# A change to a kernel

A Trainium2 kernel in raw Bass. Each change is traced through the code before it is run; then its result is given, and at the end why.

## The inputs

From the reference program:

~~~python
D_MODEL = 1024
BATCH = 1
SEQ = 256
DEPTH = 1
DEC_BATCH = 1
DEC_SEQ = 2048
PAST_LEN = 256
GRID_W = 64
CONV_DIM = 512
CONV_WIDTH = 31
N_HEADS = 8
QK_NOPE = 64
QK_ROPE = 32
V_DIM = 64
Q_LORA = 256
KV_LORA = 128
N_EXPERTS = 16
EXPERT_FF = 512
EC_FACTOR = 2
ROPE_BASE = 10000.0
Q_BLOCK = 128
EPS = 1e-6
IN_SIZES = (2 * CONV_DIM, Q_LORA, KV_LORA, QK_ROPE, 2 * D_MODEL)
IN_COLS = sum(IN_SIZES)
IN_SPLITS = tuple(int(s) for s in np.cumsum(IN_SIZES)[:-1])
kernel_name = 'hybrid_conformer_mla_ec_moe_diffusion_step'
~~~

The reference program's inputs, by name, type and shape:

~~~text
x_prompt: float32 [1, 256, 1024]
x_sample: float32 [1, 2048, 1024]
cache_ckv: float32 [1, 1, 256, 128]
cache_kpe: float32 [1, 1, 256, 32]
c: float32 [1, 1024]
c_ctx: float32 [1024]
w_ada: float32 [1, 1024, 6144]
b_ada: float32 [1, 6144]
norm1: float32 [1, 1024]
w_in: float32 [1, 1024, 3488]
conv_dw: float32 [1, 31, 512]
conv_dw_b: float32 [1, 512]
conv_ln_g: float32 [1, 512]
conv_ln_b: float32 [1, 512]
w_conv_out: float32 [1, 512, 1024]
q_norm: float32 [1, 256]
w_qb: float32 [1, 256, 768]
kv_norm: float32 [1, 128]
w_kvb: float32 [1, 128, 1024]
w_o_mla: float32 [1, 512, 1024]
w_out: float32 [1, 1024, 1024]
norm2: float32 [1, 1024]
w_router: float32 [1, 1024, 16]
w_e_gate: float32 [1, 16, 1024, 512]
w_e_up: float32 [1, 16, 1024, 512]
w_e_down: float32 [1, 16, 512, 1024]
final_norm: float32 [1024]
~~~

## The kernel

This version passes the check below. Parts that the changes do not touch are left out, as marked.

~~~python
from contextlib import ExitStack
import numpy as np
import concourse.bass as bass
from concourse import mybir
F32 = mybir.dt.float32
F32R = mybir.dt.float32r
BF16 = mybir.dt.bfloat16
U32 = mybir.dt.uint32
ACT = mybir.ActivationFunctionType
ALU = mybir.AluOpType
AX = mybir.AxisListType
P = 128
D = 1024
KD = D // P
S = 2048
PR = 256
T = S + PR
PAST = 256
KEYS = PAST + T
BLK = 512
NB = S // BLK
BLOCKS = [(b * BLK, BLK) for b in range(NB)] + [(S, PR)]
CONV = 512
CT = CONV // P
# ... lines 25 to 30 left out
E = 16
FF = 512
CAP = 2 * S // E
CAPP = 2 * PR // E
LIST = 64
EPS = 1e-6
# ... lines 37 to 43 left out
def wait(eng, sem, value):
    if not isinstance(value, int) or value > 0:
        eng.wait_ge(sem, value)
# ... lines 47 to 51 left out
class Scope:
    def __init__(self, nc, ctx, tag):
        self.nc, self.ctx, self.tag, self.numbers = nc, ctx, tag, []
        ctx.callback(self.zero_sems)
    def sb(self, name, shape, dt=F32):
        return self.ctx.enter_context(self.nc.sbuf_tensor(f"{self.tag}_{name}", shape, dt))
    def ps(self, name, shape):
        return self.ctx.enter_context(self.nc.psum_tensor(f"{self.tag}_{name}", shape, F32))
    def sem(self, name):
        sem = self.ctx.enter_context(self.nc.semaphore(f"{self.tag}_{name}"))
        self.numbers.append(sem.num)
        return sem
    def sems(self, name, n):
        return [self.sem(f"{name}{k}") for k in range(n)]
    def zero_sems(self):
# ... lines 67 to 72 left out
        with self.nc.Block() as block:
            @block.gpsimd
            def _(pool):
                for run in runs:
                    pool.sem_clear(range(run[0], run[-1] + 1))
def front_phase(nc, t, hT_hi, hT_lo, w_first, ident, silu, kept):
    AU = 16
    NBL = len(BLOCKS)
# ... lines 81 to 93 left out
    with ExitStack() as ctx:
        p = Scope(nc, ctx, "fr")
        raw = p.sb("raw", [P, KD, P])
# ... lines 97 to 105 left out
        sumsq, meansq, root, rstd = (p.sb(n, [P, 2, 2]) for n in ("sumsq", "meansq", "root", "rstd"))
# ... lines 107 to 125 left out
        sq_done, ms_done, root_done, rstd_done, z_done = (
            p.sem(n) for n in ("sq_done", "ms_done", "root_done", "rstd_done", "z_done"))
        tp_done, aff_a, aff_d, xhi_done, xlo_done = (p.sem(n) for n in ("tp_done", "aff_a", "aff_d", "xhi_done", "xlo_done"))
        hi_done, lo_done, tile_done = p.sem("hi_done"), p.sem("lo_done"), p.sem("tile_done")
        o_done, out_done, a_done, b_done = (p.sem(n) for n in ("o_done", "out_done", "a_done", "b_done"))
# ... lines 131 to 136 left out
        with nc.Block() as block:
            @block.sync
            def _(sp):
# ... lines 140 to 168 left out
            def _(pool):
# ... lines 170 to 196 left out
            def _(act):
# ... lines 198 to 201 left out
                def squares(q):
                    for u in range(2):
                        i = 2 * q + u
                        act.wait_ge(x_ld[i % 4], 16 * (i // 4) + 16)
                        wait(act, sq_done, i)
                        act.activation(junk, x[:, i % 4], ACT.Square, accum_out=sumsq[:, q % 2, u:u + 1]).then_inc(sq_done, 1)
                    act.wait_ge(ms_done, q + 1)
                    act.activation(root[:, q % 2], meansq[:, q % 2], ACT.Sqrt).then_inc(root_done, 1)
# ... lines 210 to 284 left out
            def _(pe):
# ... lines 286 to 379 left out
            def _(dve):
# ... lines 381 to 483 left out
def latents_phase(nc, t, V, ident, raw, room, other, wc_hi, wc_lo):
    NBL = len(BLOCKS)
    RING, PO, SA, SD = 2, 5, 4, 2
    TILES = [n // P for _, n in BLOCKS]
# ... lines 488 to 500 left out
    with ExitStack() as ctx:
# ... lines 502 to 517 left out
        root, rstd = p.sb("root", [P, NBL, 2, 4]), p.sb("rstd", [P, NBL, 2, 4])
# ... lines 519 to 525 left out
        const_done, sq_done, csum_done, root_done = (p.sem(n) for n in ("const_done", "sq_done", "csum_done", "root_done"))
        rstd_done, diag_done, bc_done, norm_done = (p.sem(n) for n in ("rstd_done", "diag_done", "bc_done", "norm_done"))
# ... lines 528 to 532 left out
        with nc.Block() as block:
            @block.sync
            def _(sp):
# ... lines 536 to 595 left out
            def _(act):
                def squares(b):
                    n = BLOCKS[b][1]
                    act.wait_ge(lat_ld[b % RING], 16 * (b // RING) + 16)
                    wait(act, csum_done, b)
                    act.activation(sq[:, :, 0:n], lat[:, b % RING, :, 0:n], ACT.Square).then_inc(sq_done, 1)
# ... lines 602 to 651 left out
            def _(pe):
# ... lines 653 to 664 left out
                def spread(b):
                    n = BLOCKS[b][1]
                    wait(pe, norm_done, 3 * b)
                    for x, kind in enumerate((1, 0)):
                        pe.wait_ge(diag_done, 8 * b + TILES[b] * (x + 1))
# ... lines 670 to 723 left out
            def _(pool):
                pool.memset(ones, 1.0).then_inc(const_done, 1)
                pool.memset(eps[:], EPS).then_inc(const_done, 1)
# ... lines 727 to 748 left out
            def _(dve):
                def scales(b):
                    dve.wait_ge(root_done, 2 * b + 2)
                    dve.reciprocal(rstd[:, b, :, 0:TILES[b]], root[:, b, :, 0:TILES[b]]).then_inc(rstd_done, 1)
                    dve.wait_ge(rstd_done, b + 1)
# ... lines 754 to 770 left out
                def rotate(b, i):
# ... lines 772 to 775 left out
                    if b == NB:
# ... lines 777 to 779 left out
                        dve.sem_inc(turned_done, 1)
# ... lines 781 to 807 left out
def attention_phase(nc, t, V, ident, raw, c_ld, room, other, wc_hi, wc_lo, wo_hi, wo_lo, banks, mixed, norm, eps,
                    q_lo1, k_lo1, c_hi, c_lo, sq, inv, inv_ld, norm_ld, o_st):
    NS = 9
    STEPS = [(h, b, c) for h in range(H) for b in range(NB + 1) for c in range(NS if b < NB else 1)]
# ... lines 812 to 821 left out
    def block_of(g):
        h, b, _ = STEPS[g]
# ... lines 824 to 833 left out
    for g in range(G):
        ADDS.append(ADDS[-1] + joins(g))
# ... lines 836 to 838 left out
    for g in range(G):
        UNITS.append(UNITS[-1] + halves_of(g))
# ... lines 841 to 847 left out
    BANK, BEFORE, LAST_IN = {}, {}, {}
    for at, entry in enumerate(RING):
        BANK[entry] = at % (MXB + SCB) if at < 3 * (MXB + SCB) else at % MXB
        BEFORE[entry] = LAST_IN.get(BANK[entry])
# ... lines 852 to 854 left out
        return [block_of(i) for i in (g - 2, g - 1) if i >= 0 and is_last(i)]
    def adds_over(g):
# ... lines 857 to 862 stand in the diff
        k_lo = [room[0:HQ, 2 * T + KEYS:2 * T + 2 * KEYS], k_lo1[0:HQ]]
        wraw = p.sb("wraw", [P, D])
        sums, inverse = p.sb("sums", [P, T // P]), p.sb("inverse", [P, T // P])
        divisor = p.sb("divisor", [P, 256])
        raw_k, raw_q = raw[0:HQ, 0:KEYS], raw[0:HQ, KEYS:KEYS + T]
# ... lines 868 to 871 left out
        c0, root, mean_w = raw[:, 0:2 * D].rearrange("p (k n) -> p k n", k=CT), raw[:, 4 * D:4 * D + BLK], raw[:, 4 * D + BLK:4 * D + BLK + P]
        rstd = wraw[:, 0:BLK]
# ... lines 874 to 886 left out
        first_ld = p.sems("first_ld", PIECES)
# ... lines 888 to 911 left out
        with nc.Block() as block:
            @block.sync
            def _(sp):
# ... lines 915 to 931 left out
                def store(j):
# ... lines 933 to 935 left out
                    for half in range(2):
                        at, rows = tok + half * n // 2, half * DV
                        sp.dma_start(t["o"][h * DV:(h + 1) * DV, at:at + n // 2], o[rows:rows + DV, j % 2, 0:n // 2]
                                     ).then_inc(o_st[j % 2], 16)
                        if h < H - 1:
                            sp.dma_start(t["sums"][h:h + 1, at:at + n // 2], o[rows:rows + 1, j % 2, 256:256 + n // 2]
                                         ).then_inc(o_st[j % 2], 16)
                def load_sums(h):
                    for s in range(2):
                        sp.wait_ge(o_st[s], stored(s, BH * h + BH - 1))
# ... lines 946 to 949 left out
                def load_conv():
                    sp.wait_ge(lo_piece, PIECES * (H - 1))
                    sp.wait_ge(kpe_lo, 1)
                    for s in range(2):
                        sp.dma_start(raw[:, s * 2 * D:(s + 1) * 2 * D].rearrange("p (k n) -> p k n", k=CT),
                                     t["conv"][:, s * BLK:(s + 1) * BLK].rearrange("(k p) n -> p k n", p=P)).then_inc(c_ld[s], 16)
                    sp.dma_start(norm[:], t["conv_norm"]).then_inc(norm_ld, 16)
                def load_inverse():
                    sp.wait_ge(inv_st, 16 * (H - 1))
                    sp.wait_ge(pv_mm, PER * (H - 1))
                    for h in range(H - 1):
                        sp.dma_start(inv[h % 2 * DV:h % 2 * DV + DV, h // 2, :],
                                     t["inverse"][h, 0:BLK].partition_broadcast(DV)).then_inc(inv_ld, 16)
# ... lines 963 to 981 left out
            def _(act):
                def split(h, r, rows=slice(0, NOPE)):
# ... lines 984 to 989 left out
                    src, hi, _ = piece(h % 2, r, rows)
                    act.activation(hi, src, ACT.Copy).then_inc(hi_piece, 1)
                def take_out(j):
# ... lines 993 to 995 left out
                    wait(act, o_st[j % 2], 64 * (j // 2))
# ... lines 997 to 1001 left out
                for g, (h, b, c) in enumerate(STEPS):
# ... lines 1003 to 1024 left out
                    if h == H - 1 and l in (TAIL + 3, TAIL + 4):
                        for k in ((0, 1), (2, 3))[l - TAIL - 3]:
                            act.wait_ge(c_cent, k + 1)
                            act.activation(sq[:, k], c0[:, k], ACT.Square).then_inc(c_sq, 1)
                    if h == H - 1 and l == TAIL + 7:
                        act.wait_ge(var_mm, 1)
                        act.wait_ge(conv_const, 2)
                        act.activation(root, var, ACT.Sqrt, bias=eps[:]).then_inc(c_root, 1)
                act.wait_ge(norm_ld, 16)
                for k in range(CT):
                    act.wait_ge(c_norm, k + 1)
                    act.activation(c0[:, k], c0[:, k], ACT.Silu, bias=norm[:, 1, k:k + 1]).then_inc(c_silu, 1)
# ... lines 1037 to 1039 left out
            def _(pool):
# ... lines 1041 to 1087 left out
            def _(pe):
# ... lines 1089 to 1204 left out
            def _(dve):
# ... lines 1206 to 1246 left out
                def invert(h):
                    dve.wait_ge(sums_ld, 16 * h + 16)
                    wait(dve, inv_st, 16 * h)
                    dve.reciprocal(inverse[:], sums[:]).then_inc(inv_done, 1)
                def divide(j):
# ... lines 1252 to 1254 left out
                    dve.reciprocal(divisor[:], acc[:, j % 2, 256:512]).then_inc(div_done, 1)
                    dve.wait_ge(div_done, j - first + 1)
                    before = [i for i in range(j) if i % 2 == j % 2]
                    wait(dve, o_st[j % 2], sum(64 if i < first else 32 for i in before))
# ... lines 1259 to 1269 left out
                def normed():
                    dve.wait_ge(c_root, 1)
                    dve.wait_ge(w_lo_done, len(SPLITS))
                    dve.reciprocal(rstd, root).then_inc(c_rstd, 1)
                    dve.wait_ge(norm_ld, 16)
                    dve.wait_ge(c_rstd, 1)
                    for k in range(CT):
                        dve.scalar_tensor_tensor(out=c0[:, k], in0=c0[:, k], scalar=norm[:, 0, k:k + 1], in1=rstd,
                                                 op0=ALU.mult, op1=ALU.mult).then_inc(c_norm, 1)
# ... lines 1279 to 1284 left out
                for g in range(0, G, 2):
# ... lines 1286 to 1315 left out
                    if g == G - PER + TAIL + 8:
                        normed()
# ... lines 1318 to 1323 left out
def mix_phase(nc, t, raw, c_ld, m_ld, wc_hi, wc_lo, wo_hi, wo_lo, w1_hi, w1_lo, banks, mixed, norm, eps,
              c_hi, c_lo, sq, inv, o, pm, inv_ld, o_st):
    M = D // P
    NBL = len(BLOCKS)
# ... lines 1328 to 1333 stand in the diff
        root, rstd = raw[:, 4 * D:4 * D + BLK], p.sb("rstd", [P, BLK])
        w1_raw = p.sb("w1_raw", [P, D])
        mean_w = raw[:, 4 * D + BLK:4 * D + BLK + P]
        parts, mean, var = banks[:, 0:RING], banks[:, RING], banks[:, RING + 1]
        o_ld, w1_ld = p.sem("o_ld"), p.sem("w1_ld")
        g_ld, mix_st = p.sems("g_ld", GRING), p.sems("mix_st", MRING)
        first_scaled, first_low = p.sem("first_scaled"), p.sem("first_low")
        w1_hi_done, w1_lo_done = p.sem("w1_hi_done"), p.sem("w1_lo_done")
        csum_done, mean_mm, cent_done, sq_done, sqsum_done, var_mm = (
            p.sem(n) for n in ("csum_done", "mean_mm", "cent_done", "sq_done", "sqsum_done", "var_mm"))
        root_done, rstd_done, y_done, silu_done = (p.sem(n) for n in ("root_done", "rstd_done", "y_done", "silu_done"))
# ... lines 1345 to 1363 left out
        with nc.Block() as block:
            @block.sync
            def _(sp):
                def load_c(b):
                    tok, n = BLOCKS[b]
                    wait(sp, c_lo_done, CT * (b - 2))
                    sp.dma_start(c[:, b % 2, :, 0:n], t["conv"][:, tok:tok + n].rearrange("(k p) n -> p k n", p=P)
                                 ).then_inc(c_ld[b % 2], 16)
                def load_o(b):
# ... lines 1373 to 1378 left out
                    for h in range(H - 1 if b else 0):
                        sp.dma_start(inv[h % 2 * DV:h % 2 * DV + DV, h // 2, 0:n],
                                     t["inverse"][h, tok:tok + n].partition_broadcast(DV)).then_inc(inv_ld, 16)
# ... lines 1382 to 1389 left out
                def load_mixed():
# ... lines 1391 to 1393 left out
                    sp.dma_start(raw[:, 2 * D:4 * D].rearrange("p (k n) -> p k n", k=KD),
# ... lines 1395 to 1398 left out
                for s in range(2):
                    sp.wait_ge(o_st[s], stored(s, (NB + 1) * H - 1))
# ... lines 1401 to 1423 left out
            def _(pool):
# ... lines 1425 to 1430 left out
                def scale(b):
                    n = BLOCKS[b][1]
                    pool.wait_ge(o_ld, 16 * b + 16)
                    pool.wait_ge(inv_ld, 16 * (H - 1) * (b + 1))
# ... lines 1435 to 1442 left out
                def conv_sums(b):
                    pool.wait_ge(c_ld[b % 2], 16 * (b // 2) + 16)
# ... lines 1445 to 1448 left out
                for b in range(NBL):
                    low(b, o, o_hi, o_lo, o_hi_done, CT * b, o_lo_done, 2 * M * b)
                    if b + 1 < NBL:
                        pool.wait_ge(sq_done, CT * b + CT)
# ... lines 1453 to 1461 left out
            def _(act):
# ... lines 1463 to 1468 left out
                def squares(b):
                    n = BLOCKS[b][1]
                    wait(act, var_mm, b - 1)
                    for k in range(CT):
                        act.wait_ge(cent_done, CT * (b - 1) + k + 1)
                        act.activation(sq[:, k, 0:n], c[:, b % 2, k, 0:n], ACT.Square).then_inc(sq_done, 1)
                def deviation(b):
                    n = BLOCKS[b][1]
                    act.wait_ge(var_mm, b)
                    wait(act, rstd_done, b - 1)
                    act.activation(root[:, 0:n], var[:, 0:n], ACT.Sqrt, bias=eps[:]).then_inc(root_done, 1)
# ... lines 1480 to 1502 left out
            def _(dve):
# ... lines 1504 to 1518 left out
                def first_o():
                    dve.wait_ge(o_ld, 16)
                    dve.wait_ge(inv_ld, 16 * (H - 1))
# ... lines 1522 to 1536 left out
                def normed(b):
                    n = BLOCKS[b][1]
                    dve.wait_ge(rstd_done, b)
                    dve.wait_ge(sq_done, CT * b)
                    for k in range(CT):
                        dve.scalar_tensor_tensor(out=c[:, b % 2, k, 0:n], in0=c[:, b % 2, k, 0:n], scalar=norm[:, 0, k:k + 1],
                                                 in1=rstd[:, 0:n], op0=ALU.mult, op1=ALU.mult).then_inc(y_done, 1)
# ... lines 1544 to 1556 left out
            def _(pe):
# ... lines 1558 to 1591 left out
def out_phase(nc, t, tab, pos, ident, raw, m_ld, w1_hi, w1_lo, gu_ld):
# ... lines 1593 to 1596 left out
    with ExitStack() as ctx:
# ... lines 1598 to 1607 left out
        norm = h[:, 0]
# ... lines 1609 to 1612 left out
        sumsq, meansq, root, rstd = (p.sb(n, [P, 2]) for n in ("sumsq", "meansq", "root", "rstd"))
# ... lines 1614 to 1630 left out
        sq_done, ms_done, root_done, rstd_done = (p.sem(n) for n in ("sq_done", "ms_done", "root_done", "rstd_done"))
# ... lines 1632 to 1639 left out
        over = k.sb("over", [P, QUARTERS, LIST])
# ... lines 1641 to 1645 left out
        same, before, ones = k.sb("same", [P, P]), k.sb("before", [P, P]), k.sb("ones", [P, P])
# ... lines 1647 to 1681 left out
        with nc.Block() as block:
            @block.sync
            def _(sp):
# ... lines 1685 to 1748 left out
            def _(act):
# ... lines 1750 to 1770 left out
                def squares(j, i, u):
                    act.wait_ge(x2_done, j + 1)
                    wait(act, tp_done, j - 1)
                    wait(act, h_st[u], 16 * i)
                    act.activation(h[:, u], y[:, u], ACT.Square, accum_out=sumsq[:, u:u + 1]).then_inc(sq_done, 1)
                    act.wait_ge(ms_done, j + 1)
                    act.activation(root[:, u:u + 1], meansq[:, u:u + 1], ACT.Sqrt).then_inc(root_done, 1)
# ... lines 1778 to 1819 left out
            def _(pool):
# ... lines 1821 to 1839 left out
            def _(dve):
# ... lines 1841 to 1863 left out
                def normed(j, u, s):
                    dve.wait_ge(sq_done, j + 1)
                    dve.tensor_scalar(meansq[:, u:u + 1], sumsq[:, u:u + 1], 1.0 / D, EPS, ALU.mult, ALU.add).then_inc(ms_done, 1)
                    dve.wait_ge(root_done, j + 1)
                    dve.reciprocal(rstd[:, u:u + 1], root[:, u:u + 1]).then_inc(rstd_done, 1)
                    dve.wait_ge(rstd_done, j + 1)
                    dve.scalar_tensor_tensor(out=h[:, u], in0=y[:, u], scalar=rstd[:, u:u + 1], in1=gain[:, s],
                                             op0=ALU.mult, op1=ALU.mult).then_inc(scaled, 1)
# ... lines 1872 to 1960 left out
                for r in range(ROUNDS):
# ... lines 1962 to 1984 left out
                    dve.tensor_scalar(reach[:], total, float(CAP), None, ALU.is_ge, ALU.add, accum_out=digit[:]).then_inc(digit_done, 1)
# ... lines 1986 to 2036 left out
            def _(pe):
# ... lines 2038 to 2109 left out
                for r in range(ROUNDS):
# ... lines 2111 to 2118 left out
                    if r == 12:
                        pe.wait_ge(hT_done, 2 * PAIRS)
                        pe.wait_ge(atp_done, 9)
                        pe.transpose(tbank[0:CAPP, 0], atpf[:], ident[0:E, 0:E])
# ... lines 2123 to 2136 left out
                pe.matmul(off_sum, same[:], cum[:], start=False, stop=True, skip_group_check=True).then_inc(sums_done, 1)
                pe.wait_ge(tail, 20)
                pe.wait_ge(gated, 2 * PAIRS)
# ... lines 2140 to 2147 stand in the diff
    SL = ((0, P), (P, P), (CAP, CAPP))
    with ExitStack() as ctx:
        p = Scope(nc, ctx, "moe")
        raw_gu = raw[:, 0:4 * D].rearrange("p (s g k n) -> p s g k n", s=2, g=2, k=KD)
        raw_d = p.sb("raw_d", [P, M, D])
# ... lines 2153 to 2158 left out
        yo, yo3 = p.sb("yo", [P, 2, D]), p.sb("yo3", [P, QD])
        gate, gate3 = p.sb("gate", [P, D]), p.sb("gate3", [P, QD])
        idx_g, idx_s = p.sb("idx_g", [P, 2, 4], U32), p.sb("idx_s", [P, 2, 4], U32)
        val_s = p.sb("val_s", [P, 2, 4])
        bank = [p.ps("g", [P, BLK]), p.ps("u", [P, BLK])]
        py, y3 = p.ps("py", [P, 2, D]), p.ps("y3", [P, QD])
        turn_bank = [bank[0][:], bank[1][:]] + [py[:, i, n * BLK:(n + 1) * BLK] for i in range(2) for n in range(2)]
        def turned_in(e, i, half):
            return turn_bank[2 * i + half] if isinstance(e, int) and e == 0 else turn_bank[half]
        gate_ld = p.sem("gate_ld")
        d_ld = p.sems("d_ld", M)
        ghi_done, glo_done, dhi_done, dlo_done = (p.sem(n) for n in ("ghi_done", "glo_done", "dhi_done", "dlo_done"))
        pick_done, pick_s_done, xg_ld, y_st = p.sem("pick_done"), p.sem("pick_s_done"), p.sems("xg_ld", 3), p.sems("y_st", 3)
        tp_done, xhi_done, xlo_done = p.sem("tp_done"), p.sem("xhi_done"), p.sem("xlo_done")
        g_mm, u_mm, d_mm = p.sem("g_mm"), p.sem("u_mm"), p.sem("d_mm")
        silu_done, hid_done, hhi_done, hlo_done, y_done = (
            p.sem(n) for n in ("silu_done", "hid_done", "hhi_done", "hlo_done", "y_done"))
        may_issue = p.sem("may_issue")
# ... lines 2177 to 2186 stand in the diff
            p.sem(n) for n in ("z_done", "zsq_done", "zsum_done", "zms_done", "zroot_done", "zrstd_done", "out_done"))
        tab_ld = p.sems("tab_ld", 5)
        def wait_tab(eng, e):
            if isinstance(e, int) and e < 4:
# ... lines 2191 to 2203 left out
        with nc.Block() as block:
            @block.sync
            def _(sp):
                def load_gates():
                    sp.dma_start(gate[:], t["mod"][0, 5 * D:6 * D].partition_broadcast(P)).then_inc(gate_ld, 16)
                    for g in range(4):
                        sp.dma_start(gate3[g * CAPP:(g + 1) * CAPP, :],
                                     t["mod"][1, 5 * D + g * QD:5 * D + (g + 1) * QD].partition_broadcast(CAPP)).then_inc(gate_ld, 16)
                def load(e, u, first, last):
                    for m in range(M):
# ... lines 2214 to 2216 left out
                        if not (first and m < 2):
                            sp.wait_ge(glo_done, q - 1)
                            sp.dma_start(raw_gu[:, m % 2], t["w_gate_up"][bass.ds(q, 1)].rearrange("o p g k n -> (o p) g k n")
                                         ).then_inc(gu_ld[m % 2], 16)
                        if first and m == 0:
                            for i in range(3):
                                sp.wait_ge(xg_ld[i], 16)
# ... lines 2224 to 2241 stand in the diff
                    pool.wait_ge(pick_done, e + 1)
                    pool.sem_inc(may_issue, 1)
                    for i, (_, n) in enumerate(SL):
                        pool.indirect_dma_start(xg[0:n, i], None, t["h2"], bass.IndirectOffsetOnAxis(ap=idx_g[0:n, u, i:i + 1], axis=0)
                                                ).then_inc(xg_ld[i], 16)
                def scatter(e, u):
# ... lines 2248 to 2253 stand in the diff
                                                yo[:, i], None, compute_op=ALU.add).then_inc(y_st[i], 16)
                    pool.indirect_dma_start(t["x2"].rearrange("t (g n) -> (t g) n", g=4),
                                            bass.IndirectOffsetOnAxis(ap=idx_s[:, u, 3:4], axis=0),
                                            yo3[:], None, compute_op=ALU.add).then_inc(y_st[2], 16)
                def split_gu(q, slot):
                    pool.wait_ge(ghi_done, q + 1)
                    pool.tensor_tensor(gu_lo[:, slot], raw_gu[:, slot], gu_hi[:, slot].bitcast(F32), ALU.subtract
                                       ).then_inc(glo_done, 1)
                def look_up(e):
                    for i in range(2):
                        pool.indirect_dma_start(tab[:, e, i], None, t["ranked"],
                                                bass.IndirectOffsetOnAxis(ap=pos[:, i, e:e + 1], axis=0)
                                                ).then_inc(tab_ld[min(e, 4)], 16)
                def gather_rows():
                    for i in range(3):
                        pool.wait_ge(y_st[i], 16 * (E - 1))
                    pool.wait_ge(tp_done, 6 * E)
                    pool.wait_ge(pick_s_done, 2 * E)
                    pool.sem_inc(may_issue, 1)
                    for i in range(2):
                        pool.indirect_dma_start(xg[:, i], None, t["x2"], bass.IndirectOffsetOnAxis(ap=idx_s[:, 1, i:i + 1], axis=0)
# ... lines 2275 to 2280 stand in the diff
                pool.wait_ge(glo_done, 1)
                split_gu(1, 1)
                look_up(2)
                look_up(3)
                def expert(e, u, first, last):
                    for m in range(M):
                        if m == 0 and not last:
                            pool.wait_ge(tp_done, 6 * e + 6)
                            gather(e + 1, 1 - u)
                        if not (last and m == M - 1) and not (first and m == 0):
# ... lines 2291 to 2308 stand in the diff
                                            ).then_inc(row_st[i], 16)
                pool.indirect_dma_start(t["y"].rearrange("t (g n) -> (t g) n", g=4),
                                        bass.IndirectOffsetOnAxis(ap=idx_s[:, 1, 3:4], axis=0), yo3[:], None
# ... lines 2312 to 2315 left out
            def _(act):
# ... lines 2317 to 2320 left out
                def x_hi_part(e, i, half, u):
                    n = SL[i][1]
# ... lines 2323 to 2336 stand in the diff
                    for half in range(2):
                        x_hi_part(0, i, half, 0)
                def expert(e, u, first, last):
                    for m in range(M):
                        q, slot = M * e + m, m % 2
                        if not (last and m == M - 1) and not (first and m == 0):
                            split_gu(q + 1, (m + 1) % 2, 2 * e + (m + 1) // 2)
                        act.wait_ge(d_ld[m], 16 * e + 16)
                        if not (first and m < 2):
# ... lines 2346 to 2353 stand in the diff
                        act.wait_ge(hid_done, q + 1)
                        act.activation(h_hi[:, slot], hid[:, slot, 0:CAP], ACT.Copy).then_inc(hhi_done, 1)
# ... lines 2356 to 2375 stand in the diff
                    wait_tab(dve, e)
                    for i in range(3):
                        wait(dve, xg_ld[i], 16 * (e - 1))
                    dve.tensor_copy(idx_g[:, u], tab[:, bass.ds(e, 1), :, 0].bitcast(U32).rearrange("p o i -> p (o i)")
                                    ).then_inc(pick_done, 1)
                def pick_s(e, u):
                    dve.wait_ge(gate_ld, 80)
                    for i in range(3):
                        wait(dve, y_st[i], 16 * (e - 1))
                    for dst, c, dt in ((idx_s, 0, U32), (val_s, 1, F32)):
                        dve.tensor_copy(dst[:, u], tab[:, bass.ds(e, 1), :, c].bitcast(dt).rearrange("p o i -> p (o i)")
                                        ).then_inc(pick_s_done, 1)
                def x_lo_part(e, i, half, u):
                    at0, n = SL[i]
# ... lines 2390 to 2393 left out
                def scale_y(e, u):
                    dve.wait_ge(d_mm, M * e + M)
                    dve.wait_ge(pick_s_done, 2 * e + 2)
                    for i in range(2):
                        wait(dve, y_st[i], 16 * e)
                        dve.scalar_tensor_tensor(out=yo[:, i], in0=py[:, i], scalar=val_s[:, u, i:i + 1], in1=gate[:],
                                                 op0=ALU.mult, op1=ALU.mult).then_inc(y_done, 1)
# ... lines 2401 to 2416 stand in the diff
                for i in range(3):
                    for half in range(2):
                        x_lo_part(0, i, half, 0)
                def expert(e, u, first, last):
                    for m in range(M):
                        q, slot = M * e + m, m % 2
                        if m == 0 and not last:
                            pick(e + 1, 1 - u)
                        if m == 1:
                            pick_s(e, u)
                        dve.wait_ge(dhi_done, q + 1)
# ... lines 2428 to 2436 stand in the diff
                            dve.wait_ge(hhi_done, q - 1)
                            dve.wait_ge(hlo_done, q - 1)
                            dve.wait_ge(d_mm, q - 1)
# ... lines 2440 to 2443 left out
                        if m == 0 and not first:
                            scale_y(e - 1, 1 - u)
# ... lines 2446 to 2454 stand in the diff
                    dve.wait_ge(row_ld[i], 16)
# ... lines 2456 to 2463 stand in the diff
                dve.tensor_scalar(mean_l[:, 2:3], bank[0][:, 0:1], 1.0 / D, EPS, ALU.mult, ALU.add).then_inc(zms_done, 1)
                dve.wait_ge(zroot_done, 1)
                dve.reciprocal(rstd_l[:], root_l[:]).then_inc(zrstd_done, 1)
                dve.wait_ge(zrstd_done, 1)
                for i in range(2):
                    dve.scalar_tensor_tensor(out=yo[:, i], in0=yo[:, i], scalar=rstd_l[:, i:i + 1], in1=norm[:],
# ... lines 2470 to 2477 stand in the diff
                    n = SL[i][1]
                    for k in range(4):
# ... lines 2480 to 2490 left out
                def down_prompt(slot, piece):
                    for g in range(4):
                        mm = pe.matmul(y3[g * CAPP:(g + 1) * CAPP, :], hid[:, slot, CAP:TOK], raw_d[:, piece, g * QD:(g + 1) * QD],
                                       start=(piece == 0), stop=(piece == M - 1), skip_group_check=True)
                    mm.then_inc(d_mm, 1)
# ... lines 2496 to 2505 left out
                def expert(e, u, first, last):
                    for m in range(M):
                        q, slot = M * e + m, m % 2
                        pe.wait_ge(glo_done, q + 1)
                        for g in range(2):
                            if m == 0:
                                pe.wait_ge(xlo_done, 6 * e + 6)
                            elif m > 1 and not last:
# ... lines 2514 to 2521 left out
                        if m > 0 and not last:
# ... lines 2523 to 2532 left out
                        if m > 0 and not last:
# ... lines 2534 to 2543 left out
                pe.wait_ge(norm_ld, 16 * 6)
                pe.wait_ge(silu_done, M * E)
                pe.wait_ge(zsq_done, 3)
                pe.matmul(bank[0][:, 0:1], qsame[:], sum_l[:, 2:3], start=True, stop=True).then_inc(zsum_done, 1)
def program(nc, t, upto=99):
    with ExitStack() as ctx:
# ... lines 2550 to 2560 left out
        raw = ctx.enter_context(nc.sbuf_tensor("raw", [P, KEYS + T], F32))
        gu_ld = [ctx.enter_context(nc.semaphore(f"gu_ld{k}")) for k in range(2)]
        with ExitStack() as hold:
            c_ld, m_ld = ([hold.enter_context(nc.semaphore(f"{name}{k}")) for k in range(2)] for name in ("c_ld", "m_ld"))
            other = hold.enter_context(nc.sbuf_tensor("other", [P, 2 * KEYS], F32R))
            w1_hi, w1_lo = (other[:, i * W1 * D:(i + 1) * W1 * D].rearrange("p (k d) -> p k d", d=D) for i in range(2))
            with ExitStack() as split:
# ... lines 2568 to 2575 left out
                inv_ld, norm_ld = (split.enter_context(nc.semaphore(name)) for name in ("inv_ld", "norm_ld"))
                o_st = [split.enter_context(nc.semaphore(f"o_st{k}")) for k in range(2)]
# ... lines 2578 to 2580 left out
                norm = split.enter_context(nc.sbuf_tensor("norm", [P, 2, CT], F32))
# ... lines 2582 to 2673 left out
    for k, shape in SCRATCH.items():
        t[k] = nc.dram_tensor(f"{k}_scratch", shape, F32, kind="Internal").ap()
    for k, shape in OUTS.items():
# ... lines 2677 to 2689 left out
~~~

## The check

Each version is built for the chip and then run in the instruction-level simulator with its race detector on. The run must end, and the outputs must be finite and agree with the reference within bounds. A version can fail by a data race, a semaphore race, a deadlock, NaN or inf, wrong values, a read of memory that it has not written, or a refusal by the build. The simulator fills memory that was never written with NaN and refuses most reads of bytes that still belong to an earlier tile.

## Change 1, to the kernel above

~~~diff
--- before.py
+++ after.py
@@ -857,6 +857,7 @@
         return ADDS[g + 1] if joins(g) else ADDS[g + 2]
     with ExitStack() as ctx:
         p = Scope(nc, ctx, "at")
+        p.numbers.append(norm_ld.num)
         q_hi = [room[0:HQ + 1, 0:T], other[0:HQ + 1, 0:T]]
         q_lo = [room[0:HQ, T:2 * T], q_lo1[0:HQ]]
         k_hi = [room[0:HQ + 1, 2 * T:2 * T + KEYS], other[0:HQ + 1, T:T + KEYS]]
@@ -1328,6 +1329,7 @@
     RING, GRING = 6, 4
     with ExitStack() as ctx:
         p = Scope(nc, ctx, "mx")
+        p.numbers += [sem.num for sem in (*c_ld, *o_st, inv_ld)]
         c = raw[:, 0:4 * D].rearrange("p (s k n) -> p s k n", s=2, k=CT)
         o_hi, o_lo = p.sb("o_hi", [P, CT, BLK], F32R), p.sb("o_lo", [P, CT, BLK], F32R)
         gates = p.sb("gates", [P, GRING, BLK])
@@ -2140,8 +2142,10 @@
                 pe.matmul(offs, ones[:], diag.rearrange("p q n -> p (q n)"), start=True, stop=True).then_inc(sums_done, 1)
 def moe_phase(nc, t, tab, pos, ident, raw, gu_ld):
     U, SAMPLE, TILES = 9, S // P, T // P
-    BEFORE, LATE, LATER = 4, 9, 13
     ORDER = [*range(SAMPLE, TILES), *range(SAMPLE)]
+    DONE_IN = {(E - 2, 3): (0, 1), (E - 1, 0): (2, 3), (E - 1, 1): (4, 5), (E - 1, 2): (6, 7), (E - 1, 3): (8, 9, 10, 11)}
+    AFTER = ((12, 13, 14), (15, 16, 17), (18, 19, 20))
+    LOAD_IN = ((0, 1, 2), (3, 4, 5), (6, 7, 8), range(9, TILES))
     TOK = CAP + CAPP
     QD = D // 4
     M = FF // P
@@ -2177,10 +2181,16 @@
         fx, fsq = p.sb("fx", [P, U, D]), p.sb("fsq", [P, 2, D])
         norm, norm3, qsame = p.sb("norm", [P, D]), p.sb("norm3", [P, QD]), p.sb("qsame", [P, P])
         sumsq, meansq, root, rstd = (p.sb(n, [P, U]) for n in ("sumsq", "meansq", "root", "rstd"))
+        old_rows = [raw[:, 0:D], raw[:, D:2 * D], raw_d[0:CAPP, 0]]
         xq = p.sb("xq", [P, QD])
         sum_l, mean_l, root_l, rstd_l = (p.sb(n, [P, 3]) for n in ("sum_l", "mean_l", "root_l", "rstd_l"))
         norm_ld, fx_ld, f_st, row_ld, row_st = (
             p.sem("norm_ld"), p.sems("fx_ld", U), p.sems("f_st", U), p.sems("row_ld", 3), p.sems("row_st", 3))
+        old_ld, old_st = p.sems("old_ld", 3), p.sems("old_st", 3)
+        def rows_of(n):
+            return fx[:, n % U] if n < TILES else old_rows[n - TILES]
+        def done_in(e, m):
+            return DONE_IN.get((e, m), ()) if isinstance(e, int) else ()
         sq_done, ms_done, root_done, rstd_done, f_done = (
             p.sem(n) for n in ("sq_done", "ms_done", "root_done", "rstd_done", "f_done"))
         z_done, zsq_done, zsum_done, zms_done, zroot_done, zrstd_done, out_done = (
@@ -2224,18 +2234,26 @@
                         if not first:
                             sp.wait_ge(d_mm, q - 3)
                         sp.dma_start(raw_d[:, m], t["w_down"][bass.ds(q * P, P), :]).then_inc(d_ld[m], 16)
+                        if last:
+                            load_tokens(m)
+                def load_norm():
+                    sp.dma_start(norm[:], t["final_norm"].partition_broadcast(P)).then_inc(norm_ld, 16)
+                    for g in range(4):
+                        sp.dma_start(norm3[g * CAPP:(g + 1) * CAPP, :], t["final_norm"][g * QD:(g + 1) * QD].partition_broadcast(CAPP)
+                                     ).then_inc(norm_ld, 16)
+                    sp.dma_start(qsame[:], t["quarter_same"]).then_inc(norm_ld, 16)
+                def load_tokens(m):
+                    if m == 0:
+                        load_norm()
+                    if m in (0, M - 1):
+                        for i in range(3):
+                            sp.wait_ge(y_st[i], 16 * (E - 2 if m == 0 else E - 1))
+                    for n in LOAD_IN[m]:
+                        if n >= U:
+                            sp.wait_ge(f_st[n % U], 16 * (n // U))
+                        j = ORDER[n]
+                        sp.dma_start(fx[:, n % U], t["x2"][j * P:(j + 1) * P, :]).then_inc(fx_ld[n % U], 16)
                 pairs(sp, load)
-                sp.dma_start(norm[:], t["final_norm"].partition_broadcast(P)).then_inc(norm_ld, 16)
-                for g in range(4):
-                    sp.dma_start(norm3[g * CAPP:(g + 1) * CAPP, :], t["final_norm"][g * QD:(g + 1) * QD].partition_broadcast(CAPP)
-                                 ).then_inc(norm_ld, 16)
-                sp.dma_start(qsame[:], t["quarter_same"]).then_inc(norm_ld, 16)
-                for i in range(3):
-                    sp.wait_ge(y_st[i], 16 * (E - 1))
-                for n, j in enumerate(ORDER):
-                    if n >= U:
-                        sp.wait_ge(f_st[n % U], 16 * (n // U))
-                    sp.dma_start(fx[:, n % U], t["x2"][j * P:(j + 1) * P, :]).then_inc(fx_ld[n % U], 16)
             @block.gpsimd
             def _(pool):
                 def gather(e, u):
@@ -2248,6 +2266,9 @@
                     pool.wait_ge(y_done, 3 * e + 3)
                     for i in range(3):
                         wait(pool, y_st[i], 16 * e)
+                    if isinstance(e, int) and e == E - 2:
+                        for n in range(U):
+                            pool.wait_ge(fx_ld[n], 16)
                     pool.sem_inc(may_issue, 1)
                     for i in range(2):
                         pool.indirect_dma_start(t["x2"], bass.IndirectOffsetOnAxis(ap=idx_s[:, u, i:i + 1], axis=0),
@@ -2275,6 +2296,16 @@
                                                 ).then_inc(row_ld[i], 16)
                     pool.indirect_dma_start(xq[:], None, t["x2"].rearrange("t (g n) -> (t g) n", g=4),
                                             bass.IndirectOffsetOnAxis(ap=idx_s[:, 1, 3:4], axis=0)).then_inc(row_ld[2], 16)
+                    pool.wait_ge(glo_done, M * E - 1)
+                    pool.wait_ge(d_mm, M * E - 3)
+                    for i, (_, n) in enumerate(SL):
+                        pool.indirect_dma_start(old_rows[i], None, t["x2"],
+                                                bass.IndirectOffsetOnAxis(ap=idx_s[0:n, 0, i:i + 1], axis=0)).then_inc(old_ld[i], 16)
+                def store_tokens(ns):
+                    for n in ns:
+                        pool.wait_ge(f_done, n + 1)
+                        j = ORDER[n]
+                        pool.dma_start(t["y"][j * P:(j + 1) * P, :], fx[:, n % U]).then_inc(f_st[n % U], 16)
                 look_up(0)
                 look_up(1)
                 gather(0, 0)
@@ -2291,18 +2322,26 @@
                             split_gu(M * e + m + 1, (m + 1) % 2)
                         if m == 1 and not first:
                             scatter(e - 1, 1 - u)
+                        if last and m < M - 1:
+                            store_tokens(done_in(*((e, m - 1) if m else (e - 1, M - 1))))
                         if m == 2 and last:
                             gather_rows()
+                            store_tokens(done_in(e, m))
                         if isinstance(e, int) and M * e + m < 6:
                             for ahead in range(2):
                                 look_up(4 + 2 * (M * e + m) + ahead)
                 pairs(pool, expert)
-                for n, j in enumerate(ORDER):
-                    pool.wait_ge(f_done, n + 1)
-                    pool.dma_start(t["y"][j * P:(j + 1) * P, :], fx[:, n % U]).then_inc(f_st[n % U], 16)
-                pool.wait_ge(out_done, 3)
+                store_tokens(range(8, TILES))
                 for u in range(U):
                     pool.wait_ge(f_st[u], 16 * (TILES // U))
+                pool.wait_ge(f_done, TILES + 3)
+                pool.sem_inc(may_issue, 1)
+                for i, (_, n) in enumerate(SL):
+                    pool.indirect_dma_start(t["y"], bass.IndirectOffsetOnAxis(ap=idx_s[0:n, 0, i:i + 1], axis=0), old_rows[i], None
+                                            ).then_inc(old_st[i], 16)
+                for i in range(3):
+                    pool.wait_ge(old_st[i], 16)
+                pool.wait_ge(out_done, 3)
                 pool.sem_inc(may_issue, 1)
                 for i in range(2):
                     pool.indirect_dma_start(t["y"], bass.IndirectOffsetOnAxis(ap=idx_s[:, 1, i:i + 1], axis=0), yo[:, i], None
@@ -2323,14 +2362,21 @@
                     act.wait_ge(tp_done, 6 * e + 2 * i + half + 1)
                     act.activation(x_hi[:, u, 4 * half:4 * half + 4, SL[i][0]:SL[i][0] + n],
                                    turned_in(e, i, half)[:, 0:4 * n].rearrange("p (k n) -> p k n", k=4), ACT.Copy).then_inc(xhi_done, 1)
-                def squares(n):
-                    u = n % U
-                    act.wait_ge(fx_ld[u], 16 * (n // U) + 16)
-                    wait(act, sq_done, n - 1)
-                    wait(act, rstd_done, n - U + 1)
-                    act.activation(fsq[:, n % 2], fx[:, u], ACT.Square, accum_out=sumsq[:, u:u + 1]).then_inc(sq_done, 1)
-                    act.wait_ge(ms_done, n + 1)
-                    act.activation(root[:, u:u + 1], meansq[:, u:u + 1], ACT.Sqrt).then_inc(root_done, 1)
+                def squares(ns):
+                    for n in ns:
+                        u, x = n % U, rows_of(n)
+                        c = x.shape[0]
+                        if n < TILES:
+                            act.wait_ge(fx_ld[u], 16 * (n // U) + 16)
+                        else:
+                            act.wait_ge(old_ld[n - TILES], 16)
+                        wait(act, sq_done, n - 1)
+                        wait(act, rstd_done, n - U + 1)
+                        act.activation(fsq[0:c, n % 2], x, ACT.Square, accum_out=sumsq[0:c, u:u + 1]).then_inc(sq_done, 1)
+                    for n in ns:
+                        u, c = n % U, rows_of(n).shape[0]
+                        act.wait_ge(ms_done, n + 1)
+                        act.activation(root[0:c, u:u + 1], meansq[0:c, u:u + 1], ACT.Sqrt).then_inc(root_done, 1)
                 split_gu(0, 0, 0)
                 split_gu(1, 1, 0)
                 for i in range(3):
@@ -2346,8 +2392,7 @@
                             act.wait_ge(d_mm, q - 1)
                         act.activation(d_hi[:, slot], raw_d[:, m], ACT.Copy).then_inc(dhi_done, 1)
                         if last and m == M - 1:
-                            for n in range(BEFORE):
-                                squares(n)
+                            squares(done_in(e, m))
                         act.wait_ge(g_mm, q + 1)
                         wait(act, hid_done, q)
                         act.activation(act_g[:], bank[0][:, 0:TOK], ACT.Silu).then_inc(silu_done, 1)
@@ -2356,20 +2401,18 @@
                         if m > 0 and not last:
                             x_hi_part(e + 1, m - 1, 0, 1 - u)
                             x_hi_part(e + 1, m - 1, 1, 1 - u)
+                        if not (last and m == M - 1):
+                            squares(done_in(e, m))
                 pairs(act, expert)
-                for n in range(BEFORE, LATE):
-                    squares(n)
+                for ns in AFTER:
+                    squares(ns)
                 for i in range(2):
                     act.wait_ge(z_done, i + 1)
                     act.activation(xg[:, i], yo[:, i], ACT.Square, accum_out=sum_l[:, i:i + 1]).then_inc(zsq_done, 1)
                 act.wait_ge(z_done, 3)
                 act.activation(xq[:], yo3[:], ACT.Square, accum_out=sum_l[:, 2:3]).then_inc(zsq_done, 1)
-                for n in range(LATE, LATER):
-                    squares(n)
                 act.wait_ge(zms_done, 2)
                 act.activation(root_l[:], mean_l[:], ACT.Sqrt).then_inc(zroot_done, 1)
-                for n in range(LATER, TILES):
-                    squares(n)
             @block.vector
             def _(dve):
                 def pick(e, u):
@@ -2401,16 +2444,24 @@
                     wait(dve, y_st[2], 16 * e)
                     dve.scalar_tensor_tensor(out=yo3[:], in0=y3[:], scalar=val_s[:, u, 2:3], in1=gate3[:],
                                              op0=ALU.mult, op1=ALU.mult).then_inc(y_done, 1)
-                def normed(n):
-                    u = n % U
-                    dve.wait_ge(sq_done, n + 1)
-                    wait(dve, root_done, n - U + 1)
-                    dve.tensor_scalar(meansq[:, u:u + 1], sumsq[:, u:u + 1], 1.0 / D, EPS, ALU.mult, ALU.add).then_inc(ms_done, 1)
-                    dve.wait_ge(root_done, n + 1)
-                    dve.reciprocal(rstd[:, u:u + 1], root[:, u:u + 1]).then_inc(rstd_done, 1)
-                    dve.wait_ge(rstd_done, n + 1)
-                    dve.scalar_tensor_tensor(out=fx[:, u], in0=fx[:, u], scalar=rstd[:, u:u + 1], in1=norm[:],
-                                             op0=ALU.mult, op1=ALU.mult).then_inc(f_done, 1)
+                def normed(ns):
+                    for n in ns:
+                        u, c = n % U, rows_of(n).shape[0]
+                        dve.wait_ge(sq_done, n + 1)
+                        wait(dve, root_done, n - U + 1)
+                        dve.tensor_scalar(meansq[0:c, u:u + 1], sumsq[0:c, u:u + 1], 1.0 / D, EPS, ALU.mult, ALU.add).then_inc(ms_done, 1)
+                    for n in ns:
+                        u, c = n % U, rows_of(n).shape[0]
+                        dve.wait_ge(root_done, n + 1)
+                        dve.reciprocal(rstd[0:c, u:u + 1], root[0:c, u:u + 1]).then_inc(rstd_done, 1)
+                    if ns == DONE_IN[E - 2, M - 1]:
+                        dve.wait_ge(norm_ld, 16 * 6)
+                    for n in ns:
+                        u, x = n % U, rows_of(n)
+                        c = x.shape[0]
+                        dve.wait_ge(rstd_done, n + 1)
+                        dve.scalar_tensor_tensor(out=x, in0=x, scalar=rstd[0:c, u:u + 1], in1=norm[0:c],
+                                                 op0=ALU.mult, op1=ALU.mult).then_inc(f_done, 1)
                 dve.wait_ge(ghi_done, 1)
                 dve.tensor_tensor(gu_lo[:, 0], raw_gu[:, 0], gu_hi[:, 0].bitcast(F32), ALU.subtract).then_inc(glo_done, 1)
                 pick(0, 0)
@@ -2428,9 +2479,7 @@
                         dve.tensor_tensor(d_lo[:, slot], raw_d[:, m], d_hi[:, slot].bitcast(F32), ALU.subtract
                                           ).then_inc(dlo_done, 1)
                         if last and m == M - 1:
-                            dve.wait_ge(norm_ld, 16 * 6)
-                            for n in range(BEFORE):
-                                normed(n)
+                            normed(done_in(e, m))
                         dve.wait_ge(silu_done, q + 1)
                         dve.wait_ge(u_mm, q + 1)
                         if not (first and m < 2):
@@ -2446,9 +2495,11 @@
                         if m > 0 and not last:
                             x_lo_part(e + 1, m - 1, 0, 1 - u)
                             x_lo_part(e + 1, m - 1, 1, 1 - u)
+                        if not (last and m == M - 1):
+                            normed(done_in(e, m))
                 pairs(dve, expert)
-                for n in range(BEFORE, LATE):
-                    normed(n)
+                for ns in AFTER:
+                    normed(ns)
                 scale_y(E - 1, 1)
                 dve.wait_ge(y_done, 3 * E)
                 for i in range(2):
@@ -2456,8 +2507,6 @@
                     dve.tensor_tensor(yo[:, i], yo[:, i], xg[:, i], ALU.add).then_inc(z_done, 1)
                 dve.wait_ge(row_ld[2], 16)
                 dve.tensor_tensor(yo3[:], yo3[:], xq[:], ALU.add).then_inc(z_done, 1)
-                for n in range(LATE, LATER):
-                    normed(n)
                 dve.wait_ge(zsq_done, 3)
                 dve.tensor_scalar(mean_l[:, 0:2], sum_l[:, 0:2], 1.0 / D, EPS, ALU.mult, ALU.add).then_inc(zms_done, 1)
                 dve.wait_ge(zsum_done, 1)
@@ -2470,8 +2519,6 @@
                                              op0=ALU.mult, op1=ALU.mult).then_inc(out_done, 1)
                 dve.scalar_tensor_tensor(out=yo3[:], in0=yo3[:], scalar=rstd_l[:, 2:3], in1=norm3[:],
                                          op0=ALU.mult, op1=ALU.mult).then_inc(out_done, 1)
-                for n in range(LATER, TILES):
-                    normed(n)
             @block.tensor
             def _(pe):
                 def turn(e, i, half, u):
~~~

### Trace

1. The diff in order.
- Attention: `p.numbers.append(norm_ld.num)`, so norm_ld is cleared at the end of scope "at".
- Mix: c_ld, o_st and inv_ld are added to the clear of scope "mx".
- MoE constants: BEFORE/LATE/LATER go; DONE_IN, AFTER and LOAD_IN come.
- Buffers: old_rows = raw[:, 0:D], raw[:, D:2D], raw_d[0:32, 0]; semaphores old_ld[3], old_st[3].
- SP: norm loads and token loads move into the last expert.
- Pool: scatter(14) gains nine fx_ld waits; gather_rows gathers the old rows; stores move forward; a scatter of old rows into y is added.
- ACT and DVE: squares/normed take tuples and cover n = 0..20, partly inside experts 14 and 15.

2. Counts. TILES = 2304/128 = 18, U = 9, E = 16, M = 4. DONE_IN covers 0,1 / 2,3 / 4,5 / 6,7 / 8..11 and AFTER covers 12..20, so each n occurs once, in order. LOAD_IN covers 0..8, then 9..17. Pool stores 0..7 inside the experts and 8..17 from `range(8, TILES)`.

3. Do the new clears hit a live semaphore? norm_ld gets one 16 in attention (`load_conv`), and ACT and DVE wait for it there; mix_phase is not passed it. inv_ld receives 7·16 per block for five blocks, which `scale(b)` and `first_o` consume. SP waits o_st for the last store. c_ld is awaited by conv_sums. The clear sits in its own Block after the phase. No clearing of m_ld is printed. What shows is consistent with six more semaphores reusing released numbers.

4. Can ACT at (14,3) get tile 0? It waits `fx_ld[0]` 16. SP at (15,0) needs glo_done 59 (q=58, split by Pool at (14,1)), d_mm 57 (down of q=56), and `y_st` 16·14. That last is scatter(13), issued by Pool at (14,1), which needs y_done 42 from DVE at (14,0). None of these needs ACT past (14,3). The norm loads give 1+4+1 = 6 increments, matching `16 * 6`, awaited when `ns == (0, 1)`.

5. This requires e to be a Python int for expert 14; otherwise done_in returns () and Pool's store of tile 0 would wait for ever. The body of `pairs` is left out. The code tests `isinstance(e, int)` for experts at the start and passes `last`, so peeling is evident; whether the final pair is peeled is not printed and is not guessed at.

6. Pool in expert 15. m=0: split_gu(61), then stores 0,1 on f_done 2, which DVE gives at the end of (14,3). m=1: split_gu(62) needs ghi_done 63, hence SP's m=2 load, whose wait is glo_done 61, met at Pool (14,3). ACT before that runs squares(2,3), with tile 3 from SP m=1: glo_done 60, d_mm 58. Then scatter(14) waits fx_ld[0..8]; tile 8 comes from SP m=2 after d_mm 59. That is down of q=58, independent of scatter(14). No cycle.

7. m=2: split_gu(63) comes first, so the last glo_done is not held up. Stores 4,5 use f_done 6 from DVE (15,1). gather_rows waits y_st 240, tp_done 96, pick_s_done 32, all supplied by m=1 work or earlier, then glo_done 63 and d_mm 61. Down of q=60 needs no Pool step after m=2. Stores 6,7 need f_done 8 from DVE (15,2), whose tiles SP m=2 loaded. These waits finish.

8. SP m=3: waits y_st 240, then n=9 waits f_st[0] 16, up to n=17 on f_st[8]. ACT and DVE at (15,3) need only 9,10,11, i.e. stores 0,1,2 from Pool m=0 and m=1. Store 8 follows `pairs` and needs f_done 9, which needs no tile beyond 11 in its batch. Tile 17 is first needed in (15,16,17). No circular wait.

9. DRAM x2. Tiles 0..8 are read after scatter(13) has landed (y_st 224) and before scatter(14), because of `pool.wait_ge(fx_ld[n], 16)`. Tiles 9..17 are read after y_st 240. Expert 15 is not scattered into x2. Both gathers also follow y_st 240. The Trainium skill, DMA page, says the full count is the only sign that data landed; each order here uses full counts.

10. Values. Tiles 0..8 lack expert 14. Its rows are regathered with `idx_s[0:n, 0, ...]`; pick_s(14) wrote u=0 and pick_s(15) writes u=1, so the list survives. Column 2 with 32 rows matches gather's use of idx_g, copied from the same tab column. A row shared with expert 15 is written last by yo, after `old_st`. Old rows reach y after every f_st is 32 and f_done is 21 = 18+3. The y writes are ordered.

11. Does the old gather overwrite live weights? Slot 0 of raw_gu is 2·8·128 = 2048 columns = raw[:, 0:2D]. Its last user is q=62; glo_done 63 = M·E−1 covers the split, itself behind ghi_done 63. split_gu(63) reads columns 2D:4D. raw_d[:, 0] last serves q=60, and `down_prompt` also reads raw_d, but its matmul carries the d_mm increment; 61 = M·E−3 covers it. PE's waits on dlo are in omitted lines.

12. The old gathers have no `may_issue` increment after the two new waits, unlike the other waited gathers. Is it needed? The waits stand on the same Pool queue ahead of the DMA, store_tokens issues straight after a wait, and no printed line waits on may_issue. The Trainium skill does not say such an increment is required. A small residual doubt.

13. Batched statistics. Column u = n%9. squares(9) waits rstd_done 1, so sumsq[0] and root[0] are free; n=20 waits 12. meansq reuse waits root_done n−8. Squares within a batch precede its roots; DVE's first loop matches, so within the batch ACT's ms_done wait is met by sq_done alone. fsq[n%2] is guarded by sq_done n−1. rstd is read after rstd_done n+1, and the in-place write of x follows sq_done n+1. For n=20, c=32: all operands are cut to 0:32 and start at partition 0. raw and raw_d are SBUF F32, legal for ACT, DVE and DMA.

14. Tail. ACT and DVE both run AFTER before scale_y(15)/z work; ACT waits z_done afterwards, and PE's zsum needs silu_done 64 and zsq_done 3. norm3 and qsame landed under norm_ld 96. The order of dependencies is the same on both engines.

15. Weighing. No fault follows from printed lines. The riskiest new access is the gather into raw and raw_d while expert 15 still computes, closed by `pool.wait_ge(glo_done, M * E - 1)` and `pool.wait_ge(d_mm, M * E - 3)`; next is the early read of x2, closed by the fx_ld waits. The remaining risk lies in unseen `pairs`, semaphore clears and the missing may_issue. The version is expected to pass.

Verdict before the run: it passes the check (chance of passing: 82 in 100).

### Result

The version passed the check. It also gave the right result on a Trainium2 chip.

## Why change 1 passed

A near version failed with a data race:

~~~text
RaceCondition: Single-core race (core 0)
WRITE(x2_scratch) without proper synchronization with prior op READ(x2_scratch) that updates moe_fx_ld6 to 16, but this WRITE only waited on moe_fx_ld6 >= 0 since its last clear or decrement (1 increments before that are not counted). Both are SDMA packets (numbered per (queue, engine) ring, over the whole run, in the order their producers registered them): prior is packets on HWDGE queue of SP (qSPDynamicHW) engines 0,1,2,3,4,5,6,7,8,9,10,11,12,13,14,15 (#768 on engine 0); current is packet #194 on SWDGE queue 0 (qPoolDynamic) engine 8: different DMA queues, and nothing but a waited semaphore [cut]
[cut]
~~~

From that version to this one:

~~~diff
--- before.py
+++ after.py
@@ -2246,6 +2246,7 @@
                     if m == 0:
                         load_norm()
+                    if m in (0, M - 1):
                         for i in range(3):
-                            sp.wait_ge(y_st[i], 16 * (E - 2))
+                            sp.wait_ge(y_st[i], 16 * (E - 2 if m == 0 else E - 1))
                     for n in LOAD_IN[m]:
                         if n >= U:
@@ -2266,4 +2267,7 @@
                     for i in range(3):
                         wait(pool, y_st[i], 16 * e)
+                    if isinstance(e, int) and e == E - 2:
+                        for n in range(U):
+                            pool.wait_ge(fx_ld[n], 16)
                     pool.sem_inc(may_issue, 1)
                     for i in range(2):
~~~

The change reads token tiles of x2 while expert 15 still computes, so those reads must be ordered against the accumulating scatter of expert 14. SP loads tiles 0..8 at m = 0, 1, 2 of expert 15, once `y_st` has reached 224, while Pool issues scatter(14) at m = 1. The line that keeps this right is `pool.wait_ge(fx_ld[n], 16)` for n = 0..8, ahead of the scatter.

The near version lacked it. Its message names a WRITE of x2_scratch on Pool's SWDGE queue against a READ on SP's queue that brings `moe_fx_ld6` to 16, which is the load of tile 6 at m = 2. The WRITE is likely scatter(14).

Tiles 9..17 have the opposite order: `E - 2 if m == 0 else E - 1` makes SP wait for 240 at m = 3, so scatter(14) has landed. No shown run tests that half alone.

The rule comes from the message (different queues, only a waited semaphore orders them), and the Trainium skill's DMA page agrees. The added wait closes no cycle: tile 8 needs glo_done 61 and d_mm 59, both reachable before scatter(14).

Tiles 0..8 miss expert 14, so its rows are gathered again after 240 and written to y after every `f_st` reaches 32. The rows of expert 15 are written after `old_st`.

The trace in hindsight. The forecast was right. Step 9 decided it, naming the fx_ld waits and `y_st` 240 as the two orders on x2; step 6 showed that the new wait ends and step 10 that the stale rows are replaced. The near run confirms the first order. Recounted: 224 = 16·14, 240 = 16·15, 63 = 64−1, 61 = 64−3, 21 = 18+3, 96 = 16·6. Step 3 rested on left-out code for the clears, step 5 on the omitted body of `pairs`, and step 11 on PE waits not printed. The pass settles these doubts for this build in the simulator. Step 12's doubt about the missing `may_issue` increment is settled only so far: the version passed and gave the right result on the chip. Why the increment exists is not printed.

To carry over. When DRAM loads on one DMA queue are moved ahead of an accumulating scatter on another, check both directions: the scatter must be ordered after every earlier load of rows that it may write, and every later load of such rows after the scatter; waits for the full semaphore counts do this, as here. Then check that rows read too early are fetched again and written last.
